# A change to a kernel

A Trainium2 kernel in Tile. Each change is traced through the code before it is run; then its result is given, and at the end why.

## The inputs

From the reference program:

~~~python
D_MODEL = 1024
BATCH = 1
SEQ = 512
DEPTH = 2
D_NSA = 512
D_LRU = 512
D_CONV = 512
D_MIX = D_NSA + D_LRU + D_CONV
HEAD_DIM = 64
N_HEADS = D_NSA // HEAD_DIM
N_KV = 2
N_REP = N_HEADS // N_KV
KV_W = N_KV * HEAD_DIM
L_CMP = 32
S_CMP = 16
CMP_HIDDEN = 256
L_SLC = 64
K_SEL = 16
WINDOW = 512
Q_BLOCK = 128
N_BRANCH = 3
ROPE_THETA = 10000.0
LRU_BLOCKS = 8
LRU_BLOCK_W = D_LRU // LRU_BLOCKS
LRU_CONV = 4
LRU_C = 8.0
CONV_K = 31
EPS = 1e-6
NEG = -1e30
FORCE = 1e4
COL_SIZES = (D_NSA, KV_W, KV_W, KV_W, KV_W, KV_W, KV_W, N_HEADS * N_BRANCH,
             D_NSA, D_LRU, D_LRU, D_CONV, D_CONV, D_CONV)
N_IN = D_NSA * 2 + KV_W * 6 + N_HEADS * N_BRANCH + D_LRU * 2 + D_CONV * 3
GRID_W = 64
MEM_LEN = 256
NEG_2 = -1e30
A_HEADS = 8
A_KV_HEADS = 2
B_HEADS = 8
B_KV_HEADS = 2
B_WINDOW = 128
C_HEADS = 8
C_Q_RANK = 256
C_KV_RANK = 128
C_NOPE = 64
C_ROPE = 32
C_V = 64
D_HEADS = 8
D_WIN_R = 8
D_WIN_C = 16
X_HEADS = 4
X_HEAD_DIM = 128
IN_AB = sum(AB_SIZES)
def setup_inputs(seed=0):
    out = dict(first_inputs(seed))
    for name, value in second_inputs(seed + 1).items():
        if name != "x":
            out[name + "_2"] = value
    return out
def setup_inputs(seed=0):
    import zlib
    import numpy as np
    out = dict(_drawn_inputs(seed))
    spreads = {}
    factors = {'norm_g': 3.485,
     'b_gate': 8.0,
     'cmp_pos': 8.0,
     'lru_b_a': 8.0,
     'lru_b_i': 8.0,
     'conv_dw_b': 3.587,
     'conv_ln_g': 6.511,
     'conv_ln_b': 7.163,
     'g_mix_2': 3.475,
     'g_qa_2': 8.0,
     'g_ka_2': 8.0,
     'sink_b_2': 64.0,
     'g_cq_2': 8.0,
     'g_ckv_2': 8.0,
     'rpb_d_2': 6.407,
     'g_xq_2': 7.287,
     'g_mem_2': 4.42}
    for name, (base, spread) in spreads.items():
        noise = np.random.default_rng([zlib.crc32(name.encode()), seed]).standard_normal(out[name].shape)
        drawn = base * np.exp(spread * noise) if base else spread * noise
        out[name] = __import__('jax').numpy.asarray(drawn.astype(out[name].dtype))
    for name, factor in factors.items():
        out[name] = (out[name] * factor).astype(out[name].dtype)
    return out
~~~

## The kernel

This version passes the check below. Parts that the changes do not touch are left out, as marked.

~~~python
from contextlib import ExitStack
import numpy as np
import concourse.bacc as _bacc
import concourse.bass as bass
import concourse.tile as tile
from concourse import mybir
from concourse.bass_utils import run_bass_kernel_spmd
F32 = mybir.dt.float32
F32R = mybir.dt.float32r
I32 = mybir.dt.int32
AF = mybir.ActivationFunctionType
ALU = mybir.AluOpType
AX = mybir.AxisListType.X
P = 128
T = 512
NQ = 4
D = 1024
KD = 8
EPS = 1e-6
BIG = 1e30
DEPTH = 2
FF = 2816
NF = FF // P
MEM = 256
CONV_K = 31
CPB = 8
FG = (6, 6, 5, 5)
FFN_ORDER = "pppspssddsssddssddddsdsdsddddssddddpdssdsddsdd"
KINDS = [c for c in FFN_ORDER if c in "ps"]
A_ = np.arange
def _r(a, n):
    return np.arange(a, a + n)
Q0, KC0, VC0, KS0, VS0, KW0, VW0, GL0, ZN0, UL0, ZL0, GA0, GB0, ZC0 = (
    0, 512, 640, 768, 896, 1024, 1152, 1280, 1304, 1816, 2328, 2840, 3352, 3864)
def _pair(base, j):
    return np.concatenate([_r(base + 64 * j, 64), _r(base + 64 * (4 + j), 64)])
def _blk(key, idx, rows, cols):
    return (key, idx, rows, cols)
def _cols_in1():
    order = []
    for c in range(4):
        order.append(("gb", c, _r(GB0 + P * c, P)))
        order.append(("ga", c, _r(GA0 + P * c, P)))
    for c in range(4):
        order.append(("ul", c, _r(UL0 + P * c, P)))
    return order
def plan():
    ph = {}
    def dense(name, key, idx, ncols, ktiles):
        ph[name] = [_blk(key, idx, kr, nc_) for nc_ in ncols for kr in ktiles]
    def kt(n):
        return [_r(P * k, P) for k in range(n)]
    pad24 = np.concatenate([_r(GL0, 24), -np.ones(P - 24, np.int64)])
    for l in range(DEPTH):
# ... lines 55 to 63 left out
        for kv in range(2):
            ph[f"c1{l}{kv}"] = [
                _blk("cmp_w1", (l, kv),
                     np.concatenate([_r(64 * a, 64), _r(64 * (a + 16), 64)]), _r(P * h, P))
                for h in range(2) for a in range(16)]
        ph[f"c2{l}"] = (
            [_blk("cmp_w2", (l, 0), kr, np.concatenate([_r(0, 64), _r(0, 64)])) for kr in kt(2)]
            + [_blk("cmp_w2", (l, 1), kr, np.concatenate([_r(0, 64), -np.ones(64, np.int64)]))
               for kr in kt(2)])
        ph[f"lru{l}"] = [("bd", key, l, c) for c in range(4) for key in ("lru_w_a", "lru_w_i")]
        dense(f"pw2{l}", "conv_w_pw2", (l,), [_r(P * n, P) for n in range(4)], kt(4))
        nsa_rows = [_pair(0, j) for j in range(4)]
        for nm, rows in (("oc", [_r(1024 + P * k, P) for k in range(4)]),
# ... lines 77 to 79 left out
    w = ("w_in_ab_2", (0,))
    dense("ab_a", *w, [_r(512, P)] + [_pair(0, j) for j in range(4)], kt(8))
    dense("ab_b", *w, [_r(768 + 512, P)] + [_pair(768, j) for j in range(4)], kt(8))
    ph["ab_v"] = [_blk(*w, kr, c) for kr in kt(8) for c in (_r(640, P), _r(1408, P))]
    for nm, b in (("oa", 0), ("ob", 512)):
        dense(nm, "w_out_ab_2", (0,), [_r(P * n, P) for n in range(8)],
              [_pair(b, j) for j in range(4)])
    w = ("w_in_cd_2", (0,))
    for p in range(4):
        dense(f"d{p}", *w, [_r(b + P * p, P) for b in (416, 928, 1440)], kt(8))
    padkr = np.concatenate([_r(384, 32), _r(384, 32), _r(384, 32), _r(384, 32)])
    dense("cin", *w, [_r(0, P), _r(P, P), _r(256, P), padkr], kt(8))
    dense("crope", "w_uq_2", (0,),
          [np.concatenate([_r(96 * (4 * g + j) + 64, 32) for j in range(4)]) for g in range(2)],
          kt(2))
    for p in range(4):
        a, b = 2 * p, 2 * p + 1
        ph[f"c{p}"] = (
            [_blk("w_uq_2", (0,), kr, np.concatenate([_r(96 * a, 64), _r(96 * b, 64)]))
             for kr in kt(2)]
            + [_blk("w_ukv_2", (0,), _r(0, P), np.concatenate([_r(P * a + o, 64), _r(P * b + o, 64)]))
               for o in (0, 64)])
    for nm, b in (("ocd_c", 0), ("ocd_d", 512)):
        dense(nm, "w_out_cd_2", (0,), [_r(P * n, P) for n in range(8)],
              [_r(b + P * k, P) for k in range(4)])
    for l in range(DEPTH):
        dense(f"xk{l}", "w_xkv_2", (l,), [_r(P * n, P) for n in range(4)], kt(8))
        ph[f"xv{l}"] = [_blk("w_xkv_2", (l,), kr, _r(512 + P * n, P)) for kr in kt(8) for n in range(4)]
        dense(f"xq{l}", "w_xq_2", (l,), [_r(P * n, P) for n in range(4)], kt(8))
        dense(f"xo{l}", "w_xo_2", (l,), [_r(P * n, P) for n in range(8)], kt(4))
        f0 = 0
        for g, n in enumerate(FG):
            for i in range(f0, f0 + n):
                gc, uc = _r(P * i, P), _r(FF + P * i, P)
                if KINDS[i] == "p":
                    dense(f"gu{l}_{i}", "w_gate_up_2", (l,), [gc, uc], kt(8))
                    continue
                ph[f"gu{l}_{i}"] = [
                    _blk("w_gate_up_2", (l,), _r(P * (4 * c + 2 * q + k), P), cols)
                    for c in range(2) for k, cols in ((0, gc), (1, gc), (1, uc), (0, uc)) for q in range(2)]
            dense(f"dn{l}{g}", "w_down_2", (l,), [_r(P * m, P) for m in range(8)],
                  [_r(P * (f0 + i), P) for i in range(n)])
            f0 += n
    return ph
PLAN = plan()
def chunk_size(name):
    return 6 if name.startswith("vg") else CPB
CHUNK0 = {}
_n = 0
for _k, _v in PLAN.items():
    CHUNK0[_k] = _n
    _n += -(-len(_v) // chunk_size(_k))
NCHUNK = _n
def pack_weights(a):
    ws = np.zeros((NCHUNK, P, CPB * P), np.float32)
    for name, blocks in PLAN.items():
        cs = chunk_size(name)
        for b, spec in enumerate(blocks):
            dst = ws[CHUNK0[name] + b // cs][:, (b % cs) * P:(b % cs + 1) * P]
            if spec[0] == "bd":
                _, key, l, c = spec
                dst[0:64, 0:64] = a[key][l, 2 * c]
                dst[64:128, 64:128] = a[key][l, 2 * c + 1]
                continue
            key, idx, rows, cols = spec
            w = a[key][idx]
# ... lines 146 to 149 left out
    def __init__(self):
        self.at = {}
        self.parts = []
        self.n = 0
    def add(self, name, arr):
        arr = np.asarray(arr)
        arr = arr.reshape(P, -1)
        self.at[name] = (self.n, arr.shape[1])
        self.parts.append(arr)
        self.n += arr.shape[1]
    def table(self):
        return np.ascontiguousarray(np.concatenate(self.parts, axis=1).astype(np.float32))
def _v(vec):
    return np.asarray(vec).reshape(-1, P).T
# ... lines 164 to 166 left out
        for nm in ("norm_g", "g_mix_2", "g_xq_2", "g_mem_2", "g_ffn_2"):
            c.add(f"{nm}{l}", _v(a[nm][l]))
        c.add(f"lcw{l}", np.asarray(a["lru_conv_w"][l]).reshape(4, 4, P).transpose(2, 1, 0))
        for nm in ("lru_conv_b", "lru_b_a", "lru_b_i", "lru_lam", "conv_dw_b", "conv_ln_g", "conv_ln_b"):
            c.add(f"{nm}{l}", _v(a[nm][l]))
        c.add(f"dww{l}", np.asarray(a["conv_dw_w"][l]).reshape(CONV_K, 4, P).transpose(2, 1, 0))
        for kv in range(2):
# ... lines 174 to 180 left out
    for nm in ("g_qa_2", "g_ka_2"):
# ... lines 182 to 194 left out
    for par in range(2):
# ... lines 196 to 224 left out
    def ang(pos, dim):
        inv = (10000.0 ** (-np.arange(0, dim, 2, dtype=np.float64) / dim)).astype(np.float32)
        return (pos.astype(np.float32)[:, None] * inv[None, :]).astype(np.float32)
# ... lines 228 to 238 left out
def three(q, k):
    return [(q[0], k[0]), (q[1], k[0]), (q[0], k[1])]
CONSTS = build_consts()
CONST_TABLE = CONSTS.table()
ROPE_TABLES = build_tables()
PCOLS = None
class Net:
    SLOTS = {"xh": 16, "a": 16, "d": 4, "n": 2, "z": 8, "c": 4, "p": 6}
    NPT = 6
    REV = ()
    XPRI, XN = 2000000, 4
    CROSS0 = "kNqkkqAqkkqAAAAAAA"
    CROSS1 = "kNkqqkqAqkkAAAAAAA"
    AB = "bbbbbAsAsAsrAssArArArrABooBBBooBBoBooomB"
    WPRI = 1000000
    RPRI = 900000
    NW = {"w": 6}
    CD_FIRST = "000iiii01rAA111B2rB2223CC333DD4D444"
    CD_SECOND = "65E565EoooF6oFG7G77oHooHm"
    CFG = {
        "b": dict(lay="msssstto", spare="msss", dense="ms", tok="ssss", stat="t", ahead=1, pv=-200, sc="vvvv", cp=0, low=-4000, wp=0),
        "a": dict(lay="msssstto", spare="msss", dense="ms", tok="ssss", stat="t", ahead=1, pv=-200, sc="vvvv", cp=0, low=-4000, wp=0),
        "x": dict(lay="mmssttoo", spare="mmss", dense="ms", tok="mmss", stat="t", ahead=1, pv=-200, sc="avav", cp=0, low=-4000, wp=0),
        "f": dict(lay="mmssttoo", spare="mmss", dense="ms", tok="mmoo", stat="o", ahead=1, pv=-200, sc="avav", cp=0, low=-4000, wp=0),
        "c": dict(lay="msssstto", spare="msss", dense="ms", tok="ssss", stat="t", ahead=1, pv=-200, sc="vvvv", cp=0, low=-4000, wp=0),
    }
    def __init__(self, tc, ctx, ap, pcols):
        self.tc, self.nc, self.ap, self.pc = tc, tc.nc, ap, pcols
        pool = lambda name, **k: ctx.enter_context(tc.tile_pool(name=name, **k))
        self.cp = pool("cp", bufs=1)
        self.sp = pool("sp", bufs=1)
        self.pp = None
        self.nchunk = self.nsplit = self.wp = 0
        self.held = []
        self.ncopy = 0
        self.twice = False
        self.late = None
        self.pins, self.last = "", {}
        self.mhl, self.rsm = [], None
        self.exps = []
        self.spare = []
        self.quiet, self.ndense = True, 0
    def f(self, tag, name, shape=(P, T), dt=F32):
        return self.sp.tile(list(shape), dt, name=name, tag=tag, bufs=self.SLOTS[tag])
    def r(self, tag, name, shape=(P, T)):
        return self.f(tag, name, shape, F32R)
    def pt(self, name, shape=(P, 2, T), dt=F32R):
        return self.sp.tile(list(shape), dt, name=name, tag="pt", bufs=self.NPT)
    def small(self, name, shape, dt=F32, bufs=4):
        return self.sp.tile(list(shape), dt, name=name, tag=f"sm_{name}", bufs=bufs)
    def lay(self, layout):
        if self.pp is not None:
            self.pp.__exit__(None, None, None)
        self.pp = self.tc.tile_pool(name="pp", bufs=1, space=bass.MemoryType.PSUM)
        self.pool, self.banks = self.pp.__enter__(), layout
        self.exps = []
    def enter(self, stage):
        self.c = self.CFG[stage]
        if self.c["lay"] != self.banks:
            self.lay(self.c["lay"])
    def ps(self, use):
        return self.pool.tile([P, T], F32, name=f"ps_{use}", tag=use, bufs=self.banks.count(use))
    def par(self, name, i=0, n=1):
        o, w = self.pc.at[name]
        t = self.params0 if o + i + n <= KD else self.params
        return t[:, o + i:o + i + n]
    def con(self, name, i=0, n=None):
        o, w = CONSTS.at[name]
        return self.consts[:, o + i:o + i + (w if n is None else n)]
    def mul(self, out, a, b, eng=None):
        (eng or self.nc.vector).tensor_tensor(out=out, in0=a, in1=b, op=ALU.mult)
    def add(self, out, a, b, eng=None):
        (eng or self.nc.vector).tensor_tensor(out=out, in0=a, in1=b, op=ALU.add)
    def sub(self, out, a, b, eng=None):
        (eng or self.nc.vector).tensor_tensor(out=out, in0=a, in1=b, op=ALU.subtract)
    def stt(self, out, a, s, b, op0=ALU.mult, op1=ALU.mult):
        self.nc.vector.scalar_tensor_tensor(out=out, in0=a, scalar=s, in1=b, op0=op0, op1=op1)
    def ts(self, out, a, s1, s2=None, op0=ALU.mult, op1=ALU.add):
        if s2 is None:
            self.nc.vector.tensor_scalar(out=out, in0=a, scalar1=s1, scalar2=None, op0=op0)
        else:
            self.nc.vector.tensor_scalar(out=out, in0=a, scalar1=s1, scalar2=s2, op0=op0, op1=op1)
    def act(self, out, in_, func, **k):
        return self.nc.scalar.activation(out, in_, func, **k)
    def run_of(self, fns, after=None):
        first = last = fns[0]()
        if after is not None:
            self.tc.add_manual_dep(
                first.ins, after.ins.name,
                mybir.DependencyInfo(mybir.DependencyClass.Sync, mybir.DependencyReason.DATA), reason="run_of")
        with self.tc.high_priority(offset=self.RPRI), self.tc.issue_after(first.ins):
            for fn in fns[1:]:
                last = fn()
        return last
    def split(self, hi, lo, src, scale=None):
        if scale is None:
            self.nc.scalar.copy(hi, src)
            self.sub(lo, src, hi.bitcast(F32))
        else:
            self.act(hi, src, AF.Copy, scale=scale)
            self.stt(lo, src, scale, hi.bitcast(F32), op1=ALU.subtract)
    def hl(self, tag, src, name="h"):
        h, l = self.r(tag, name + "h"), self.r(tag, name + "l")
        self.split(h, l, src)
        return h, l
    def mm3(self, out, a, b, first, last):
        (ah, al), (bh, bl) = a, b
        mm = self.nc.tensor.matmul
        mm(out, ah, bh, start=first, stop=False)
        mm(out, ah, bl, start=False, stop=False)
        return mm(out, al, bh, start=False, stop=last)
    def weights(self, name, raw=False, keep=0):
        cs = chunk_size(name)
        nb = len(PLAN[name])
        nc = self.nc
        for c in range(-(-nb // cs)):
            n = min(cs, nb - c * cs) * P
            self.nchunk += 1
            with self.tc.high_priority(offset=self.WPRI * (4 if self.nchunk == 1 else 1)):
                w = lambda nm, dt, tag: self.sp.tile([P, CPB * P], dt, name=nm, tag=tag, bufs=self.NW[tag])
                wr = w("wr", F32, "w")
                nc.sync.dma_start(out=wr[:, :n], in_=self.ap["ws"][CHUNK0[name] + c][:, :n])
                if not raw:
                    if c < keep:
                        wh, wl = (self.pt(nm, [P, CPB * P]) for nm in ("wkh", "wkl"))
                    else:
                        wh, wl = w("wh", F32R, "w"), w("wl", F32R, "w")
                    nc.scalar.copy(wh[:, :n], wr[:, :n])
                    self.nsplit += 1
                    g = self.nsplit % 4 < self.wp
                    self.sub(wl[:, :n], wr[:, :n], wh[:, :n].bitcast(F32), nc.gpsimd if g else None)
            for b in range(n // P):
                yield wr[:, b * P:(b + 1) * P] if raw else (wh, wl, b * P)
    def wblk(self, w, n=P):
        wh, wl, o = next(w)
        return wh[:, o:o + n], wl[:, o:o + n]
    def dense_tile(self, w, rhs):
        self.ndense += 1
        tags = self.c["dense"] if self.quiet else "m"
        ps = self.ps(self.spare.pop(0) if self.spare else tags[self.ndense % len(tags)])[:, :rhs[0][0].shape[-1]]
        for k, b in enumerate(rhs):
            last = self.mm3(ps, self.wblk(w), b, k == 0, k == len(rhs) - 1)
        if self.late is not None:
            late, self.late = self.late, None
            with self.tc.issue_after(last.ins):
                late()
        return ps
    def tok_major(self, name, xhl, ncol, nblk, evac, tokens=T, after=None):
        w = self.weights(name)
        nt = tokens // P
        tags = self.c["tok"]
        pss = [self.ps(tags[i])[:, :ncol] for i in range(nt)]
        mm = self.nc.tensor.matmul
        for k, (h, l) in enumerate(xhl):
            wh, wl, o = next(w)
            for _ in range(nblk - 1):
                next(w)
            bh, bl = wh[:, o:o + ncol], wl[:, o:o + ncol]
            last = k == len(xhl) - 1
            for i in range(nt):
                sl = slice(i * P, (i + 1) * P)
                mm(pss[i], h[:, sl], bh, start=k == 0, stop=False)
                mm(pss[i], h[:, sl], bl, start=False, stop=False)
                mm(pss[i], l[:, sl], bh, start=False, stop=last)
        for i in range(nt):
            evac(i, pss[i])
# ... lines 405 to 432 left out
    def row_stats(self, srcs, ntok=T):
        n = ntok // P
        ps = self.ps(self.c["stat"])
        for c in range(n):
            for i, src in enumerate(srcs):
                self.nc.tensor.matmul(ps[:, c:c + 1], src[:, c * P:(c + 1) * P], self.con("ones"),
                                      start=i == 0, stop=i == len(srcs) - 1)
        return ps[:, :n]
    def bcast(self, cols, n):
        ps = self.ps(self.c["stat"])
        for c in range(n):
            self.nc.tensor.matmul(ps[:, c * P:(c + 1) * P], cols[:, c:c + 1].to_broadcast([P, P]),
                                  self.con("ident"), start=True, stop=True)
        return ps[:, :n * P]
    def sumsq(self, tiles, ntok=T, eng=None):
        acc, n = None, len(tiles)
        for i, x in enumerate(tiles):
            s = self.f("n", "sq")[:, :ntok]
            self.act(s, x, AF.Square)
            if acc is None:
                acc = s
            elif i < n - 1 or eng is None:
                self.add(acc, acc, s, eng or self.nc.gpsimd)
        return [acc, s] if eng is not None else [acc]
    def rb_tile(self, rs, n):
        rb = self.sp.tile([P, T], F32, name="rb", tag="rb", bufs=2)[:, :n * P]
        self.nc.scalar.copy(rb, self.bcast(rs, n))
        return rb
    def rstd(self, sq, width, ntok=T, eng=None):
        n = ntok // P
        m, rs = (self.small(f"{nm}{n}", [P, n]) for nm in ("m", "rs"))
        self.ts(m, self.row_stats(sq, ntok), 1.0 / width, EPS)
        self.rsqrt(rs, m, n, eng)
        return rs, self.rb_tile(rs, n)
    def norm(self, gname):
        sq = self.sumsq(self.X)
        out = self.normed(lambda k: self.par(gname, k))
        def late():
            self.rs, self.RB = self.rstd(sq, D)
        self.late = late
        self.spare = list(self.c["spare"])
        return out
    def normed(self, g):
        out = []
        for k in range(KD):
            h, l = self.r("xh", "xh"), self.r("xh", "xl")
            self.split(h, l, self.X[k], g(k))
            out.append((h, l))
        return out
# ... lines 482 to 517 left out
        self.spare = list(self.c["spare"])
        return out
    def residual_tiles(self, name, rhs):
        w = self.weights(name)
        for n in range(KD):
            assert len(rhs) * KD == len(PLAN[name])
            ps = self.dense_tile(w, rhs)
            self.add(self.X[n], ps, self.X[n])
            yield
    def residual(self, name, rhs):
        for _ in self.residual_tiles(name, rhs):
            pass
# ... lines 530 to 554 left out
    def rope_swap(self, src, half=32):
        sw = self.f("d", "rs_")
        for b in range(P // half):
            o = b ^ 1
            self.nc.scalar.dma_start(out=sw[half * b:half * b + half], in_=src[half * o:half * o + half])
        return sw
    def rope_apply(self, src, sw, tab):
        c, s = tab
        self.mul(src, src, c)
        self.mul(sw, sw, s)
        self.add(src, src, sw, self.nc.gpsimd if self.c is self.CFG["b"] else None)
        return src
    def rope(self, src, tab, half=32):
        return self.rope_apply(src, self.rope_swap(src, half), tab)
# ... lines 569 to 582 left out
        for _ in range(4):
# ... lines 584 to 592 left out
        self.act(cos, ab, AF.Sin, scale=-1.0, bias=self.con("halfpi"))
# ... lines 594 to 597 left out
    def tab_tiles(self):
        return [self.sp.tile([P, T], F32, name=f"tab{i}", tag="tab", bufs=2) for i in range(2)]
    def load_tab(self, i):
        ts = self.tab_tiles()
        for j, t in enumerate(ts):
            self.nc.sync.dma_start(out=t, in_=self.ap["tables"][2 * i + j])
        return ts
    def silu_tiles(self, name, xhl, out):
        w = self.weights(name)
        for c in range(4):
            ps = self.dense_tile(w, xhl)
            z = self.f("z", "z")
            self.stt(z, ps, 0.5, self.RB)
            th = self.f("d", "zt")
            self.act(th, z, AF.Tanh)
            self.stt(z, th, 1.0, z, op0=ALU.add)
            out.append(z)
            yield
    def attn(self, heads, jr, start, stop, M, done=None, mask=None, gate=None, sink=None, order=(0, 2), pre=None):
        nc = self.nc
        nh = len(heads)
        self.quiet = False
        for pr in order:
            ii = (pr, pr + 1)
            mn, sm, sc = (self.small(nm, [P, nh, 2]) for nm in ("mn", "sm", "sc"))
            pt = {}
            ws = [(jr(i)[1] - jr(i)[0] + 1) * P for i in ii]
            np_ = len(heads[0][0])
            shared = nh > 1 and sum(ws) <= T
            run = []
            for a, i in enumerate(ii):
                j0, j1 = jr(i)
                w = ws[a]
                if a == 0 or not shared:
                    banks = [self.ps("s") for _ in heads]
                    o = 0
                ss = [bank[:, o:o + w] for bank in banks]
                o += w
                sl, ks = slice(i * P, (i + 1) * P), slice(j0 * P, (j1 + 1) * P)
                for n in range(np_):
                    for s, hd in list(zip(ss, heads))[::-1]:
                        q, k = hd[0][n]
                        run.append(lambda s=s, q=q, k=k, n=n, sl=sl, ks=ks: nc.tensor.matmul(
                            s, q[:, sl], k[:, ks], start=n == 0, stop=n == np_ - 1))
                pt[a] = ss
                if shared and a == 0:
                    continue
                freed = len(self.exps) + nh - 1 - self.banks.count("s")
                self.last["p"] = self.run_of(run, self.exps[freed] if nh > 1 and freed >= 0 else None)
                run = []
                for n, hd in enumerate(heads):
                    for c in range(2) if shared else (a,):
                        s, m = pt[c][n], mn[:, n, c:c + 1]
                        if mask is not None:
                            self.last["v"] = nc.vector.tensor_tensor_reduce(
                                out=s, in0=s, in1=mask(n, ii[c]), scale=1.0,
                                scalar=3e38 if hd[3] is None else hd[3], op0=ALU.add, op1=ALU.min, accum_out=m)
                        else:
                            self.last["v"] = nc.vector.tensor_reduce(out=m, in_=s, op=ALU.min, axis=AX)
                        p = self.f("p", "p")[:, :ws[c]]
                        e = self.act(p, s, AF.Exp, scale=-1.0, bias=m, accum_out=sm[:, n, c:c + 1])
                        pt[n, c] = p
                    self.exps.append(e)
            if sink is not None:
                es = self.small("es", [P, nh, 2])
                self.add(es, mn, sink)
                self.act(es, es, AF.Exp)
                self.add(sm, sm, es)
            nc.vector.reciprocal(out=sc, in_=sm)
            if gate is not None:
                self.mul(sc, sc, gate(pr))
            ends = (start and pr == order[0], stop and pr == order[1])
            step = [pre] if pre and pr == order[0] else []
            step += [lambda ii=ii, pt=pt, sc=sc, ends=ends: self.attn_back(heads, ii, pt, sc, jr, *ends)]
            self.held.append(step + ([done] if done and pr == order[1] else []))
            self.run_held(self.c["ahead"])
            yield
    def run_held(self, ahead=0):
        while len(self.held) > ahead:
            for fn in self.held.pop(0):
                fn()
        self.quiet = self.quiet or not self.held
    def attn_back(self, heads, ii, pt, sc, jr, start, stop):
        nc, pr = self.nc, ii[0]
        pts = []
# ... lines 683 to 717 left out
    def outs(self):
        box = []
        def pre():
            box.append(self.ps("o"))
            return box[0]
        return box, pre, lambda r: (lambda: box[0][r])
    def out_to(self, ys, box):
        def done():
            y = (self.r("z", "yh"), self.r("z", "yl"))
            self.split(y[0], y[1], box[0])
            ys.append(y)
        return done
    FIRST = "/UU4cGUpGGUKGkGKZZ/gZGkZkBkQ|AkOOkGGOk/NOAAQkkQAQVM"
    SECOND = "NTQTATACA/NAMAACCCTTNTATQA/TTM|MATAATATTA3"
    def block1(self, l):
        xhl = self.norm(f"norm_g{l}")
        z = {k: [] for k in ("zl", "zn", "zc")}
        steps = {"U": self.lru_front(l, xhl), "G": self.conv_front(l, xhl), "K": self.compress(l, xhl),
                 "B": self.lru_back(l, z["zl"]), "T": self.conv_tail(l, z["zc"])}
        for key, nm in (("Z", "zl"), ("N", "zn"), ("C", "zc")):
# ... lines 738 to 743 left out
        for ch in self.FIRST + self.SECOND:
# ... lines 745 to 757 left out
    def pinned(self, gen):
        with ExitStack() as ctx:
            for e in self.pins:
                if e in self.last:
                    ctx.enter_context(self.tc.issue_after(self.last[e].ins))
            next(gen, None)
    def conv_front(self, l, xhl):
        nc, par = self.nc, self.par
        w = self.weights(f"glu{l}")
        self.ys = []
        for c in range(4):
# ... lines 769 to 775 left out
            up = self.sp.tile([P, 544], F32, name="up", tag="up", bufs=3)
# ... lines 777 to 789 left out
        nc, par, ys = self.nc, self.par, self.ys
# ... lines 791 to 801 left out
        _, rb = self.rstd(self.sumsq(ys, eng=nc.vector), 512)
# ... lines 803 to 825 left out
    def halves(self, name, rhs):
        for n, _ in enumerate(self.residual_tiles(name, rhs)):
            if n % 2:
                yield
    def lru_front(self, l, xhl):
        nc, par = self.nc, self.par
        w = self.weights(f"ul{l}")
        xcs = []
        for c in range(4):
            ps = self.dense_tile(w, xhl)
            up = self.sp.tile([P, 516], F32, name="lup", tag="lup", bufs=1)
# ... lines 837 to 867 left out
        for m2, _, _ in self.lru:
# ... lines 869 to 883 left out
    def lru_consts(self):
        nc, ts, mul = self.nc, self.ts, self.mul
        mk = lambda n: self.cp.tile([P, 8], F32, name=n)
# ... lines 887 to 912 left out
        nc, par = self.nc, self.par
        w = self.weights(f"kcvc{l}")
        t2s = []
        for kv in range(2):
# ... lines 917 to 935 left out
        for kv in range(2):
# ... lines 937 to 956 left out
        ps = self.ps("t")[:, :64]
# ... lines 958 to 978 left out
    def nsa(self, l, xhl, zn):
        nc, par = self.nc, self.par
        w = self.weights(f"qk{l}")
        kk, q = {}, []
        for nm in "sw":
# ... lines 984 to 995 left out
        gates = self.small("gates", [P, NQ, 24], bufs=1)
        def evac(i, ps):
            rs = self.rs[:, i:i + 1]
            for n, nm in enumerate("sw"):
                self.act(v[nm][:, i, :], ps[:, n * P:(n + 1) * P], AF.Copy, scale=rs)
            g = gates[:, i, :]
            self.stt(g, ps[:, 256:280], rs, par(f"bg{l}", 0, 24), op1=ALU.add)
            self.act(g, g, AF.Tanh, scale=0.5)
            self.ts(g, g, 0.5, 0.5)
# ... lines 1005 to 1036 left out
        def out(j, box):
            self.mul(zn[j], box[0], zn[j])
            mixed.append(self.hl("a", zn[j], "mn"))
        for j in range(4):
            box, take, row = self.outs()
            def first(j=j, take=take):
                self.mm3(take(), tuple(x[:, j % 2] for x in vc), (pch[:, j // 2, :], pcl[:, j // 2, :]), True, False)
            for n, nm in enumerate("sw"):
# ... lines 1045 to 1073 left out
    def mixer_ab(self):
        nc, par = self.nc, self.par
        xhl = self.norm_twice("final_g", "g_mix_20") if self.twice else self.norm("g_mix_20")
# ... lines 1077 to 1084 left out
        v = [self.f("c", "abv", (P, 2, 256)) for _ in range(2)]
        def evac(i, ps):
            self.act(v[i // 2][:, i % 2, :], ps, AF.Copy, scale=self.rs[:, i:i + 1])
        rs = self.head_rms(us)
# ... lines 1089 to 1105 left out
        def b_dense():
            w = self.weights("ab_b")
            for j in range(5):
                ps = self.dense_tile(w, xhl)
                ub.append(self.f("a", "bu"))
                self.stt(ub[j], ps, -1.0 if j == 0 else 0.125, self.RB)
                yield
        def b_swap():
            for j in range(5):
                sw.append(self.rope_swap(ub[j]))
                yield
        def b_rope():
            for j in range(5):
                with self.tc.issue_after(self.last["v"].ins):
                    qb.append(self.hl("xh", self.rope_apply(ub[j], sw[j], tab1), "q"))
                yield
        nsink = self.small("nsink", [P, 8], bufs=1)
        self.ts(nsink, par("sink", 0, 8), -1.0)
        band = self.con("band")
        def band_mask(i):
            return band[:, P if i == 0 else 0:256 if i == 3 else 384]
        def branch(br, q, k, ys):
            for j in range(4):
                box, take, row = self.outs()
                hs = []
                for g in range(2):
                    h = 4 * g + j
                    rows = slice(64 * g, 64 * g + 64)
                    cs = slice(128 * br + 64 * g, 128 * br + 64 * g + 64)
                    hs.append((three(tuple(x[rows] for x in q[j]), tuple(x[rows] for x in k)),
                               lambda jj, cs=cs: v[jj // 2][:, jj % 2, cs],
                               row(rows), nsink[:, h:h + 1] if br else None))
                if br == 0:
                    yield from self.attn(hs, lambda i: (0, 3), True, True, 64, self.out_to(ys, box), pre=take)
                else:
                    sink = par("sink", 0, 8)[:, j::4].unsqueeze(2).to_broadcast([P, 2, 2])
                    yield from self.attn(hs, lambda i: (max(0, i - 1), min(3, i + 1)), True, True, 64,
                                         self.out_to(ys, box), pre=take, mask=lambda n, i: band_mask(i), sink=sink)
        steps = {"b": b_dense(), "s": b_swap(), "r": b_rope(), "A": branch(0, qa, ka, ya),
                 "o": self.residual_tiles("oa", ya)}
        for ch in self.AB:
            if ch == "B" and "B" not in steps:
                self.run_held()
                steps["B"] = branch(1, qb[1:], qb[0], yb)
            if ch == "m":
                self.memory(0)
            else:
                next(steps[ch], None)
        self.run_held()
        for _ in steps["o"]:
            pass
        if self.rsm is None:
            self.memory(0)
        self.enter("x")
        self.residual("ob", yb)
    def feat_norm(self, us, gname, width, tag):
        _, rb = self.rstd(self.sumsq(us), width)
        out = []
        for k, u in enumerate(us):
            self.stt(u, u, self.par(gname, k), rb)
            out.append(self.hl(tag, u, "c"))
        return out
    def to_tok(self, src, v):
        pt = self.ps("t")
        for c in range(NQ):
            self.nc.tensor.transpose(pt[:, c * P:(c + 1) * P], src[:, c * P:(c + 1) * P], self.con("ident"))
        self.nc.scalar.copy(v.rearrange("p n q -> p (n q)"), pt)
    def mixer_cd(self):
        nc, par = self.nc, self.par
        xhl = self.norm("g_mix_21")
        full = lambda i: (0, 3)
        scale = float(96 ** -0.5)
        def c_in():
            w = self.weights("cin")
            for j in range(4):
                ps = self.dense_tile(w, xhl)
                u = self.f("c", "cu")
                self.stt(u, ps, -1.0 if j == 3 else 1.0, self.RB)
                us.append(u)
                yield
        def d_proj(p, out):
            w = self.weights(f"d{p}")
            uu = []
            for s in (0.125, -1.0, 1.0):
# ... lines 1190 to 1225 left out
        def c_proj(p, out):
            w = self.weights(f"c{p}")
            fs = []
            for which in range(2):
                ps = self.dense_tile(w, cq if which == 0 else ckv)
                pair = []
                for g in range(2):
                    h = 2 * p + g
                    rows = slice(64 * g, 64 * g + 64)
                    rrow = slice(64, 96) if g == 0 else slice(32, 64)
                    zrow = slice(96, 128) if g == 0 else slice(0, 32)
                    hr = slice(32 * (h % 4), 32 * (h % 4) + 32)
                    f = self.f("d", "cf")
                    self.act(f[rows], ps[rows], AF.Copy, scale=scale if which == 0 else -1.0)
                    nc.gpsimd.memset(f[zrow], 0.0)
                    nc.scalar.dma_start(out=f[rrow], in_=rot[0 if which else 1 + h // 4][hr])
                    pair.append(self.hl("xh", f, "qk"))
                fs.append(pair)
                yield
            ps = self.dense_tile(w, ckv)
            vf = self.f("d", "cvf")
            nc.scalar.copy(vf, ps)
            v = self.f("a", "cv", (P, NQ, P))
            self.to_tok(vf, v)
            out.extend((*fs, v))
            yield
        def c_attn(p, fq, fk, v):
            box, take, row = self.outs()
            hs = []
            for g in range(2):
                rows = slice(64 * g, 64 * g + 64)
                hs.append((three(fq[g], fk[g]), lambda jj, rows=rows: v[:, jj, rows], row(rows), None))
            yield from self.attn(hs, full, True, True, 64, self.out_to(yc, box), pre=take)
        us, cq, ckv, rot, ys, yc = ([] for _ in range(6))
        dq, cqkv = [[] for _ in range(4)], [[] for _ in range(4)]
        steps = {"i": c_in(), "r": c_prep(), "o": self.residual_tiles("ocd_d", ys)}
        for p in range(4):
            steps["0123"[p]], steps["ABCD"[p]] = d_proj(p, dq[p]), d_attn(p, dq[p])
            steps["4567"[p]] = c_proj(p, cqkv[p])
        self.last = {}
        for ch in self.CD_FIRST:
            if ch in "|/":
                self.pins = "p" if ch == "|" else ""
            elif ch in "ABCD":
                next(steps[ch], None)
            else:
                self.pinned(steps[ch])
        self.run_held()
        for p in range(4):
            steps["EFGH"[p]] = c_attn(p, *cqkv[p]) if cqkv[p] else None
        for ch in self.CD_SECOND:
            if ch == "m":
                self.memory(1)
                continue
            i = "EFGH".find(ch)
            if i >= 0 and steps[ch] is None:
                steps[ch] = c_attn(i, *cqkv[i])
            if ch in "|/":
                self.pins = "p" if ch == "|" else ""
            elif i >= 0:
                next(steps[ch], None)
            else:
                self.pinned(steps[ch])
        self.pins = ""
        for ch in "Ho":
            for _ in steps[ch]:
                pass
        self.run_held()
        if not self.mhl:
            self.memory(1)
        self.enter("x")
        self.residual("ocd_c", yc)
    def memory(self, l):
        nc, par = self.nc, self.par
        ms = []
        for i in range(KD // 2):
            m = self.f("d", "mem", (P, 2, MEM))
            nc.sync.dma_start(out=m, in_=self.ap["mem"][:, 2 * i:2 * i + 2])
            ms += [m[:, k, :] for k in range(2)]
            if i % 2 == 0:
                mh, ml = self.pt("mh", [P, 4, MEM]), self.pt("ml", [P, 4, MEM])
            for k in (2 * i, 2 * i + 1):
                self.split(mh[:, k % 4, :], ml[:, k % 4, :], ms[k], par(f"g_mem_2{l}", k))
                self.mhl.append((mh[:, k % 4, :], ml[:, k % 4, :]))
            if self.rsm is None:
                if i == 0:
                    acc = self.f("n", "msq", (P, 2, MEM))
                    self.act(acc, m, AF.Square)
                else:
                    sq = self.f("n", "msq", (P, 2, MEM))
                    self.act(sq, m, AF.Square)
                    self.add(acc, acc, sq, nc.gpsimd)
        if self.rsm is None:
            self.rsm = self.cp.tile([P, 2], F32, name="rsm")
            self.RBm = self.cp.tile([P, MEM], F32, name="RBm")
            m = self.small("m2", [P, 2])
            ps = self.ps(self.c["stat"])
            for c in range(2):
                for e in range(2):
                    nc.tensor.matmul(ps[:, c:c + 1], acc[:, e, c * P:(c + 1) * P], self.con("ones"),
                                     start=e == 0, stop=e == 1)
            self.ts(m, ps[:, :2], 1.0 / D, EPS)
            self.rsqrt(self.rsm, m, 2)
            nc.scalar.copy(self.RBm, self.bcast(self.rsm, 2))
    def memory_kv(self, l, kt, vt):
        if not self.mhl:
            self.memory(l)
        mhl, self.mhl = self.mhl, []
        w = self.weights(f"xk{l}")
        self.spare = list(self.c["spare"])
        for h in range(4):
            if h % 2 == 0:
                kh_, kl_ = self.r("a", "xkh", (P, 2, MEM)), self.r("a", "xkl", (P, 2, MEM))
            ps = self.dense_tile(w, mhl)
            f = self.f("d", "xkf")[:, :MEM]
            self.stt(f, ps, -1.0, self.RBm)
            self.split(kh_[:, h % 2, :], kl_[:, h % 2, :], f)
            kt.append((kh_[:, h % 2, :], kl_[:, h % 2, :]))
            yield
        def evac(i, ps):
            a = self.f("a", "xv")
            self.act(a, ps, AF.Copy, scale=self.rsm[:, i:i + 1])
            vt.append(a)
        self.tok_major(f"xv{l}", mhl, T, 4, evac, MEM)
        yield
    def cross(self, l):
        kt, vt, xhl, ys, qs = [], [], [], [], []
        def q_tiles():
            w = self.weights(f"xq{l}")
            for h in range(4):
                ps = self.dense_tile(w, xhl)
                f = self.f("d", "xqf")
                self.stt(f, ps, float(P ** -0.5), self.RB)
                qs.append(self.hl("a", f, "q"))
                yield
        def heads():
            for h in range(4):
                box, take, row = self.outs()
                cs = slice(P * h, P * h + P)
                yield from self.attn([(three(qs[h], kt[h]), lambda jj, cs=cs: vt[jj][:, cs], row(slice(0, P)), None)],
                                     lambda i: (0, 1), True, True, P, self.out_to(ys, box), pre=take)
        steps = {"k": self.memory_kv(l, kt, vt), "q": q_tiles(), "A": heads()}
        for ch in (self.CROSS0, self.CROSS1)[l]:
            if ch == "N":
                xhl += self.norm(f"g_xq_2{l}")
            else:
                next(steps[ch], None)
        self.run_held()
        self.residual(f"xo{l}", ys)
    def gate_up(self, name, xhl, _):
        w = self.weights(name)
        pg = self.dense_tile(w, xhl)
        z, th, u = (self.f("d", nm) for nm in ("fg", "ft", "fu"))
        self.stt(z, pg, 0.5, self.RB)
        self.act(th, z, AF.Tanh)
        self.stt(z, th, 1.0, z, op0=ALU.add)
        pu = self.dense_tile(w, xhl)
        self.mul(u, pu, self.RB)
        self.mul(z, z, u)
        return z, u
    def halves_combined(self, gname):
        h = T // 2
        slots = iter([("c", T)] * 4 + [("p", T)] * 6 + [("up", 544)] * 3 + [("lup", 516)] + [("tab", T)] * 2)
        bufs = dict(self.SLOTS, up=3, lup=1, tab=2)
        out = []
        for q in range(KD // 2):
# ... lines 1392 to 1394 left out
            self.sub(ta[:, :h], x1[:, h:], x1[:, :h])
            self.act(ta[:, :h], ta[:, :h], AF.Copy, scale=g1)
            self.stt(ta[:, h:], x2[:, h:], g2, ta[:, :h], op1=ALU.subtract)
            self.act(tb[:, :h], x1[:, h:], AF.Copy, scale=g1)
            self.stt(tb[:, :h], x2[:, h:], g2, tb[:, :h], op1=ALU.subtract)
            self.stt(tb[:, h:], x2[:, :h], g2, ta[:, h:], op1=ALU.subtract)
            ts = []
            for t in (ta, tb):
                parts = []
                for nm in ("th", "tl"):
                    tag, n = next(slots)
                    parts.append(self.sp.tile([P, n], F32R, name=nm, tag=tag, bufs=bufs[tag])[:, :T])
                self.split(*parts, t)
                ts += [tuple(x[:, e * h:e * h + h] for x in parts) for e in range(2)]
            out.append(ts)
        return out
    def gate_up7(self, name, xhl, ts):
        nc, h, q = self.nc, T // 2, 2 * P
        px, py, pz, pv = (self.ps(t) for t in "msto")
        p1, p2, p3, p4, p5, p7, p6 = px[:, :h], px[:, h:], py[:, :h], py[:, h:], pz[:, :h], pz[:, h:], pv[:, :h]
        ends = (p2, p3, p7, p6)
        begun = {}
        def product(out, bank, w, o, b, first, last):
            a = tuple(x[:, o:o + P] for x in w)
            if first and bank in begun:
                with self.tc.issue_after(begun[bank].ins):
                    self.mm3(out, a, b, False, last)
            else:
                m = nc.tensor.matmul(out, a[0], b[0], start=first, stop=False)
                if first:
                    begun[bank] = m
                nc.tensor.matmul(out, a[0], b[1], start=False, stop=False)
                nc.tensor.matmul(out, a[1], b[0], start=False, stop=last)
        for c in range(2):
            self.nchunk += 1
            with self.tc.high_priority(offset=self.WPRI):
                wr, sm = (self.pt(nm, [P, CPB * P], F32) for nm in ("wr7", "ws7"))
                nc.sync.dma_start(out=wr, in_=self.ap["ws"][CHUNK0[name] + c])
                wah, wal, wsh, wsl = (self.sp.tile([P, CPB * P], F32R, name=nm, tag="w", bufs=self.NW["w"])
# ... lines 1434 to 1471 left out
        xhl = self.norm(f"g_ffn_2{l}")
# ... lines 1473 to 1475 left out
        for ch in FFN_ORDER:
# ... lines 1477 to 1499 left out
    def setup(self):
# ... lines 1501 to 1503 left out
        self.X = [self.cp.tile([P, T], F32, name=f"X{k}") for k in range(KD)]
        self.params = self.cp.tile([P, self.pc.n], F32, name="params")
        self.params0 = self.cp.tile([P, KD], F32, name="params0")
        self.consts = self.cp.tile([P, CONSTS.n], F32, name="consts")
# ... lines 1508 to 1541 left out
def pack_inputs(a):
    pc = build_params(a)
    x = np.ascontiguousarray(a["x"][0].T.reshape(KD, P, T))
    mem = np.ascontiguousarray(a["mem_2"][0].T.reshape(KD, P, MEM).transpose(1, 0, 2))
    pos = np.ascontiguousarray(np.repeat(a["positions"].reshape(1, T), P, axis=0))
    arrs = {
        "x": x, "mem": mem, "positions": pos, "ws": pack_weights(a), "params": pc.table(),
        "consts": CONST_TABLE, "tables": ROPE_TABLES, "strips": build_strips(a),
    }
    return pc, arrs
def build_program(pc, arrs, stages=None):
    nc = _bacc.Bacc("TRN2", target_bir_lowering=False, num_devices=1)
    ap = {n: nc.dram_tensor(n, v.shape, mybir.dt.from_np(v.dtype), kind="ExternalInput").ap()
          for n, v in arrs.items()}
    out = nc.dram_tensor("out_0_dram", (KD, P, T), F32, kind="ExternalOutput").ap()
    with tile.TileContext(nc, schedule_with_timeline_sim=True) as tc, ExitStack() as ctx:
        Net(tc, ctx, ap, pc).build(out, stages)
    return nc
def kernel(**inputs):
    a = {n: np.asarray(v) for n, v in inputs.items()}
    pc, arrs = pack_inputs(a)
    nc = build_program(pc, arrs)
    if not nc.is_finalized():
        nc.finalize()
    r = run_bass_kernel_spmd(nc, [arrs], core_ids=[0])
    o = np.asarray(r.results[0]["out_0_dram"])
    return np.ascontiguousarray(o.reshape(D, T).T.reshape(1, T, D))
~~~

## The check

Each version is built for the chip and then run in the instruction-level simulator with its race detector on. The run must end, and the outputs must be finite and agree with the reference within bounds. A version can fail by a data race, a semaphore race, a deadlock, NaN or inf, wrong values, a read of memory that it has not written, or a refusal by the build. The simulator fills memory that was never written with NaN and refuses most reads of bytes that still belong to an earlier tile. Tile gives a tile its slot at its first write; tiles of one tag take their slots in the order in which the code first writes them, while other ready work may be reordered; a deadlock over slots is found when the kernel is built. The race detector takes semaphore waits and drains, with what follows from them, as order. Queue order serves between TensorE's matmuls and transposes, except in the row-tile case below; on another engine it does not order a compute instruction's write after an earlier compute instruction's read, whatever the distance. It also counts as data races, when nothing orders them, two engines on one PSUM bank and 32-partition quadrant, reads included; two matmuls from different row tiles of one tiling mode into one bank and quadrant; and two Pool instructions in which different Q7 cores both read or both write the same 16 partitions, the cores being counted from each operand's start partition. A wait on an engine's compute instruction covers its earlier compute instructions. Most reads of SBUF or PSUM bytes last written under another tensor's name are refused, padding included.

## Change 1, to the kernel above

~~~diff
--- before.py
+++ after.py
@@ -104,7 +104,8 @@
               [_r(b + P * k, P) for k in range(4)])
     for l in range(DEPTH):
         dense(f"xk{l}", "w_xkv_2", (l,), [_r(P * n, P) for n in range(4)], kt(8))
-        ph[f"xv{l}"] = [_blk("w_xkv_2", (l,), kr, _r(512 + P * n, P)) for kr in kt(8) for n in range(4)]
+        ph[f"xv{l}"] = [_blk("w_xkv_2", (l,), kr, _r(512 + P * (2 * e + n), P))
+                        for e in range(2) for kr in kt(8) for n in range(2)]
         dense(f"xq{l}", "w_xq_2", (l,), [_r(P * n, P) for n in range(4)], kt(8))
         dense(f"xo{l}", "w_xo_2", (l,), [_r(P * n, P) for n in range(8)], kt(4))
         f0 = 0
@@ -247,9 +248,9 @@
     NPT = 6
     REV = ()
     XPRI, XN = 2000000, 4
-    CROSS0 = "kNqkkqAqkkqAAAAAAA"
+    CROSS0 = "NqqqqAAAAAAAA"
     CROSS1 = "kNkqqkqAqkkAAAAAAA"
-    AB = "bbbbbAsAsAsrAssArArArrABooBBBooBBoBooomB"
+    AB = "bbbbbAsAsm(AkAkkAskAksAksrArrrrBooBBBooBBoBooooB"
     WPRI = 1000000
     RPRI = 900000
     NW = {"w": 6}
@@ -275,6 +276,7 @@
         self.late = None
         self.pins, self.last = "", {}
         self.mhl, self.rsm = [], None
+        self.kv = None
         self.exps = []
         self.spare = []
         self.quiet, self.ndense = True, 0
@@ -293,9 +295,14 @@
         self.pool, self.banks = self.pp.__enter__(), layout
         self.exps = []
     def enter(self, stage):
+        self.wp = 0
         self.c = self.CFG[stage]
         if self.c["lay"] != self.banks:
             self.lay(self.c["lay"])
+    def split_by(self, ch):
+        if ch in ")[(":
+            self.wp = 2 * ")[(".index(ch)
+        return ch in ")[("
     def ps(self, use):
         return self.pool.tile([P, T], F32, name=f"ps_{use}", tag=use, bufs=self.banks.count(use))
     def par(self, name, i=0, n=1):
@@ -1144,11 +1151,16 @@
         steps = {"b": b_dense(), "s": b_swap(), "r": b_rope(), "A": branch(0, qa, ka, ya),
                  "o": self.residual_tiles("oa", ya)}
         for ch in self.AB:
+            if self.split_by(ch):
+                continue
             if ch == "B" and "B" not in steps:
                 self.run_held()
                 steps["B"] = branch(1, qb[1:], qb[0], yb)
             if ch == "m":
                 self.memory(0)
+                self.kv = self.new_kv(0)
+            elif ch == "k":
+                next(self.kv[2])
             else:
                 next(steps[ch], None)
         self.run_held()
@@ -1264,6 +1276,8 @@
             steps["4567"[p]] = c_proj(p, cqkv[p])
         self.last = {}
         for ch in self.CD_FIRST:
+            if self.split_by(ch):
+                continue
             if ch in "|/":
                 self.pins = "p" if ch == "|" else ""
             elif ch in "ABCD":
@@ -1274,6 +1288,8 @@
         for p in range(4):
             steps["EFGH"[p]] = c_attn(p, *cqkv[p]) if cqkv[p] else None
         for ch in self.CD_SECOND:
+            if self.split_by(ch):
+                continue
             if ch == "m":
                 self.memory(1)
                 continue
@@ -1302,11 +1318,14 @@
             m = self.f("d", "mem", (P, 2, MEM))
             nc.sync.dma_start(out=m, in_=self.ap["mem"][:, 2 * i:2 * i + 2])
             ms += [m[:, k, :] for k in range(2)]
-            if i % 2 == 0:
+            if l == 0:
+                mh, ml = (self.r("xh", nm, (P, 2, MEM)) for nm in ("mh", "ml"))
+            elif i % 2 == 0:
                 mh, ml = self.pt("mh", [P, 4, MEM]), self.pt("ml", [P, 4, MEM])
             for k in (2 * i, 2 * i + 1):
-                self.split(mh[:, k % 4, :], ml[:, k % 4, :], ms[k], par(f"g_mem_2{l}", k))
-                self.mhl.append((mh[:, k % 4, :], ml[:, k % 4, :]))
+                e = k % (4 if l else 2)
+                self.split(mh[:, e, :], ml[:, e, :], ms[k], par(f"g_mem_2{l}", k))
+                self.mhl.append((mh[:, e, :], ml[:, e, :]))
             if self.rsm is None:
                 if i == 0:
                     acc = self.f("n", "msq", (P, 2, MEM))
@@ -1330,11 +1349,17 @@
     def memory_kv(self, l, kt, vt):
         if not self.mhl:
             self.memory(l)
+        assert len(self.mhl) == KD
         mhl, self.mhl = self.mhl, []
         w = self.weights(f"xk{l}")
-        self.spare = list(self.c["spare"])
+        if self.quiet:
+            self.spare = list(self.c["spare"])
         for h in range(4):
-            if h % 2 == 0:
+            if h % 2 == 0 and l == 0:
+                kh_, kl_ = (self.sp.tile([P, n], F32R, name=nm, tag=tag, bufs=b)[:, :T].rearrange("p (e m) -> p e m", e=2)
+                            for nm, tag, n, b in (("xkh", "up", 544, 3),
+                                                  ("xkl", "lup", 516, 1) if h else ("xkl", "up", 544, 3)))
+            elif h % 2 == 0:
                 kh_, kl_ = self.r("a", "xkh", (P, 2, MEM)), self.r("a", "xkl", (P, 2, MEM))
             ps = self.dense_tile(w, mhl)
             f = self.f("d", "xkf")[:, :MEM]
@@ -1342,14 +1367,36 @@
             self.split(kh_[:, h % 2, :], kl_[:, h % 2, :], f)
             kt.append((kh_[:, h % 2, :], kl_[:, h % 2, :]))
             yield
-        def evac(i, ps):
-            a = self.f("a", "xv")
-            self.act(a, ps, AF.Copy, scale=self.rsm[:, i:i + 1])
-            vt.append(a)
-        self.tok_major(f"xv{l}", mhl, T, 4, evac, MEM)
-        yield
+        vt += [self.f("a" if l else "c", "xv") for _ in range(2)]
+        w = self.weights(f"xv{l}")
+        mm = self.nc.tensor.matmul
+        for e in range(2):
+            ps = self.ps("m")
+            first = None
+            for k, (h, lo) in enumerate(mhl):
+                wh, wl, o = next(w)
+                next(w)
+                bh, bl = wh[:, o:o + MEM], wl[:, o:o + MEM]
+                for i in range(2):
+                    sl, out = slice(i * P, i * P + P), ps[:, i * MEM:(i + 1) * MEM]
+                    with ExitStack() as ctx:
+                        if k == 0 and i:
+                            ctx.enter_context(self.tc.issue_after(first.ins))
+                        x = mm(out, h[:, sl], bh, start=k == 0 and i == 0, stop=False)
+                        first = first or x
+                        mm(out, h[:, sl], bl, start=False, stop=False)
+                        mm(out, lo[:, sl], bh, start=False, stop=k == KD - 1 and i == 1)
+            for i in range(2):
+                self.act(vt[i][:, e * MEM:(e + 1) * MEM], ps[:, i * MEM:(i + 1) * MEM], AF.Copy,
+                         scale=self.rsm[:, i:i + 1])
+            yield
+    def new_kv(self, l):
+        kt, vt = [], []
+        return kt, vt, self.memory_kv(l, kt, vt)
     def cross(self, l):
-        kt, vt, xhl, ys, qs = [], [], [], [], []
+        xhl, ys, qs = [], [], []
+        kt, vt, kv = self.kv if self.kv else self.new_kv(l)
+        self.kv = None
         def q_tiles():
             w = self.weights(f"xq{l}")
             for h in range(4):
@@ -1364,13 +1411,14 @@
                 cs = slice(P * h, P * h + P)
                 yield from self.attn([(three(qs[h], kt[h]), lambda jj, cs=cs: vt[jj][:, cs], row(slice(0, P)), None)],
                                      lambda i: (0, 1), True, True, P, self.out_to(ys, box), pre=take)
-        steps = {"k": self.memory_kv(l, kt, vt), "q": q_tiles(), "A": heads()}
+        steps = {"k": kv, "q": q_tiles(), "A": heads()}
         for ch in (self.CROSS0, self.CROSS1)[l]:
             if ch == "N":
                 xhl += self.norm(f"g_xq_2{l}")
             else:
                 next(steps[ch], None)
         self.run_held()
+        assert len(kt) == 4 and len(vt) == 2
         self.residual(f"xo{l}", ys)
     def gate_up(self, name, xhl, _):
         w = self.weights(name)
~~~

### Trace

1. The hunks in order.
- `plan`: blocks of `xv{l}` reordered for both layers, as e (2) × kr (8) × n (2).
- Class strings: `CROSS0` loses its k letters; `AB` gains `(` and k letters and moves m. `CROSS1` appears only as context.
- `__init__`, `enter`, `split_by`: `kv`, and `wp` set to 0, 2 or 4.
- `mixer_ab`, `mixer_cd`: loops skip the split letters; in `mixer_ab` m builds `self.kv` and k advances it.
- `memory`: layer 0 takes `mh`, `ml` from tag `xh` in pairs of k-tiles; layer 1 keeps `pt`.
- `memory_kv`: layer 0 keys in `up`/`lup`; values in two tiles, through one `m` bank per column half; yields change.
- `cross`: takes `self.kv` or a new generator; an assert at the end.

2. Weight order. Each half of `xv` has 16 blocks, two chunks of 8. At e = 0, k = 0, the loop takes block 0 (`o` = 0), skips block 1 and reads `wh[:, 0:256]`, columns 512..767. At k = 3, `o` = 768 and the read ends at 1024. At k = 4 a new chunk starts. At e = 1, k = 7, blocks 30 and 31 are columns 768..1023. The destination `vt[i][:, e * MEM:(e + 1) * MEM]` matches, so head h finds its columns at 128h.

3. Do two groups in one bank clear each other? Only k = 0, i = 0 has `start`. The first i = 1 matmul runs under `issue_after(first.ins)`, so it follows the clear on the TensorE queue. By the Trainium skill's PSUM page, a matmul without the first flag overwrites where the bit is clear, so the i = 1 half starts fresh; later products accumulate. One `stop` comes at k = 7, i = 1, and that page says the last flag has no observable effect. ScalarE reads wait for the TensorE writes of the bank under Tile. The two halves pass through tag `m` in turn.

4. Letters of the new `AB`. It has b 5, A 8, s 5, r 5, B 8, o 9 and k 6. `branch(0)` yields 4 × 2 = 8; the ninth o meets `next(..., None)`. The k branch is `next(self.kv[2])` with no default, and `memory_kv` yields 4 key heads and 2 value halves, which is 6. No StopIteration follows, and layer 0 is complete before `cross(0)`.

5. Slots of `xh` (16). `xhl` fills 16, but all five b come before m, so its readers precede. `mh` and `ml` take 8; the last k precedes the first r, and the five r need 10 more. The eight released by `xhl` serve first, then those released by `mh`/`ml`. Waits point only at earlier work.

6. Slots of `d` (4). Does the fifth swap stall? The order is sw0, sw1, four mem tiles, three xkf, sw2, xkf, sw3, sw4, then r. sw4 is a fifth live swap tile and waits for sw0. Its release needs the first `rope_apply`, later in code, which reads ub0, sw0 and the table and needs no new `d` tile. Its `issue_after(self.last["v"].ins)` points at a reduction of the seventh A, which does not need sw4. Ready work may pass the waiting DMA, so no cycle closes in the printed lines. The middle of `attn_back` is left out.

7. Keys in `up`/`lup`. h = 0 takes two `up`; h = 2 takes the third `up` and the one `lup`. Slices of 544 or 516 columns are cut to 512 and viewed as two 256-column halves; both are written by `split`, and only those are read. F32R in these tags is also used by `halves_combined`, which belongs to the later feed-forward. For values, tag `c` holds two `abv` and two `xv`, which is 4 of 4 in the printed lines.

8. GpSimd. `(` gives `wp` = 2 × 2 = 4, so `nsplit % 4 < 4` always sends `wl` to gpsimd. Its operands `wr`, `wh`, `wl` are all SBUF, so the ban on PSUM is not touched. `enter("x")` restores 0.

9. Layer 1. Here `self.kv` is None, so `cross(1)` makes a new generator and `CROSS1` alone advances it. The old `memory_kv` yielded after each of four heads and once after `tok_major`: five resumptions did everything. The new one needs six: four heads, e = 0, e = 1. `CROSS1` is not altered. Its k letters are one before N, two between N and the first A, and two after that A: five. Is there a draining loop? After the letters `cross` runs only `self.run_held()`, the assert and `self.residual`. Nothing resumes the generator.

10. Following the count. Resumptions 1..4 yield the four key heads. The fifth executes `vt += [self.f("a" if l else "c", "xv") for _ in range(2)]`, runs e = 0, writes `vt[0][:, 0:256]` and `vt[1][:, 0:256]`, and yields. The e = 1 pass never runs. `assert len(kt) == 4 and len(vt) == 2` is satisfied, since both tiles entered the list before any half was written.

11. Readers. `heads` passes `cs = slice(P * h, P * h + P)` and `vt[jj][:, cs]`. Heads 0 and 1 read columns 0..255, written. Head 2 reads 256..383 and head 3 reads 384..511, on both tiles. No printed line writes them under name `xv` in layer 1. Slots of tag `a` have carried earlier tiles, so the bytes are either another tile's or never written. The partial write gives the tile a slot, so the build has no visible reason to stop.

12. Remaining places. `memory(1)` runs with `mhl` empty, because layer 0's generator took it, so `assert len(self.mhl) == KD` sees 8. Layer 1 uses `k % 4` in `pt` tiles of four; layer 0 uses `k % 2`. `spare` is left alone while attention is in flight, keeping dense tiles on `m`. These close.

13. Weighing. The `d` order of step 6 is only a possible stall, with no cycle shown. The missing sixth resumption in `CROSS1` holds on every schedule: the second half of layer 1's values is read and never written. The forecast is a refused read in the second cross attention; the remaining doubt is the count of k letters in that string.

Verdict before the run: it reads memory that it has not written, or goes out of bounds (chance of passing: 22 in 100).

### Result

The version read memory that it had not written, or went out of bounds.

~~~text
RuntimeError: Attempt to read data for sbuf tensor xv_17063 (id: 2551) accessed memory that's potentially conflicting with
  - ch_14561 (line 284, 
~~~

## Trying a fix

Steps 9 to 11 found this: `xv_17063` is layer 1's tag `a` value tile, and `ch_14561` (line 284, the return in `f`), likely `feat_norm`'s, its slot's earlier occupant. The message is cut there. `CROSS1` must supply a sixth k before heads 2 and 3; `AB` has six.

~~~diff
--- before.py
+++ after.py
@@ -250,5 +250,5 @@
     XPRI, XN = 2000000, 4
     CROSS0 = "NqqqqAAAAAAAA"
-    CROSS1 = "kNkqqkqAqkkAAAAAAA"
+    CROSS1 = "kNkqqkqAqkkkAAAAAAA"
     AB = "bbbbbAsAsm(AkAkkAskAksAksrArrrrBooBBBooBBoBooooB"
     WPRI = 1000000
~~~

The sixth resumption writes columns 256 to 511 of both tiles before the second A, so before any values are read. Tag `a` still holds four key, two value and eight query tiles, 14 of 16, and the second half takes an `m` bank of the two. The weights stay two chunks per half. The remaining risk is a new slot wait, or a second fault, such as wrong values, hidden behind the refused read. Chance of passing: 85 in 100.

The patched version passed the check.

The run confirms the sixth k: the passing check met no refused read and no second fault, though the patched version was not run on a chip. The patch cures the fault, because both column halves are now written, and it gives up no part of the change. Naming `feat_norm` as the source of `ch` rests partly on left-out lines, as the try's "likely" says. `assert len(kt) == 4 and len(vt) == 2` would still miss a half that was never written, and could be tightened.

## Why change 1 failed

The rule comes from the check: most reads of bytes that still belong to an earlier tile are refused, and creating a tile or writing part of it does not cover the rest. Before the change five resumptions sufficed, since `self.tok_major(f"xv{l}", mhl, T, 4, evac, MEM)` filled all the columns in one step. By the code, a chip would multiply leftover bytes into heads 2 and 3: wrong values (not run).

The trace in hindsight. Step 9 decided it, and the patched version bears out its count: one more k letter was enough. Steps 10 and 11 carried the count to the pass that the generator never ran and to the readers of its columns.

The message settles what step 11 left open: the bytes were another tile's, not bytes never written. The program reached the simulator, so the slot stall weighed in step 6 was not found by the build, and the passing run shows that the left-out part of `attn_back` hid none. The `c` total in step 7 covers printed tiles only, but no slot fault appeared there either.

To carry over. When a generator gains a yield, count its resumptions against every string or loop that drives it, for each layer, including strings that the change leaves alone. A check on list length does not show that the listed tiles were filled.
